# A change to a kernel

A Trainium2 kernel in Tile. Each change is traced through the code before it is run; then its result is given, and at the end why.

## The inputs

From the reference program:

~~~python
D_MODEL = 2048
BATCH = 1
SEQ = 256
DEPTH = 2
DEC_BATCH = 1
DEC_SEQ = 64
PAST_LEN = 256
CHUNK = 64
HEAD_DIM = 128
A_HEADS = 8
A_KV_HEADS = 2
A_GROUP = A_HEADS // A_KV_HEADS
WINDOW = 128
B_HEADS = 8
B_PAST_CHUNKS = 8
B_BAND_PAST = B_PAST_CHUNKS * CHUNK
REL_CLIP = 128
C_HEADS = 16
C_Q_RANK = 768
C_KV_RANK = 512
C_NOPE = 128
C_ROPE = 64
C_V = 128
Q_BLOCK = 128
D_FF = 4 * D_MODEL
PLE_DIM = 256
ROPE_THETA = 10000.0
LN_EPS = 1e-5
RMS_EPS = 1e-6
NEG_INF = -1e30
DEEPNORM_ALPHA = (2 * DEPTH) ** 0.25
DEEPNORM_BETA = (8 * DEPTH) ** -0.25
N_AB_LAYERS = (DEPTH + 1) // 2
N_C_LAYERS = DEPTH // 2
A_Q_W = A_HEADS * HEAD_DIM
A_KV_W = A_KV_HEADS * HEAD_DIM
B_W = B_HEADS * HEAD_DIM
AB_IN_W = A_Q_W + 2 * A_KV_W + 3 * B_W
AB_MIX_W = A_Q_W + B_W
C_IN_W = C_Q_RANK + C_KV_RANK + C_ROPE
kernel_name = 'chunk_streaming_hybrid_swa_band_mla'
~~~

The reference program's inputs, by name, type and shape:

~~~text
x_prompt: float32 [1, 256, 2048]
x_sample: float32 [1, 64, 2048]
cache_a_k: float32 [1, 1, 128, 2, 128]
cache_a_v: float32 [1, 1, 128, 2, 128]
cache_b_k: float32 [1, 1, 256, 8, 128]
cache_b_v: float32 [1, 1, 256, 8, 128]
cache_c_kv: float32 [1, 1, 256, 512]
cache_c_krope: float32 [1, 1, 256, 64]
p_prompt: float32 [2, 1, 256, 256]
p_sample: float32 [2, 1, 64, 256]
w_in_ab: float32 [1, 2048, 4608]
sinks_a: float32 [1, 8]
rel_bias_b: float32 [1, 8, 257]
w_out_ab: float32 [1, 2048, 2048]
w_in_c: float32 [1, 2048, 1344]
g_q_c: float32 [1, 768]
w_q_b_c: float32 [1, 768, 3072]
g_kv_c: float32 [1, 512]
w_kv_b_c: float32 [1, 512, 4096]
w_out_c: float32 [1, 2048, 2048]
ln1_g: float32 [2, 2048]
ln1_b: float32 [2, 2048]
ln2_g: float32 [2, 2048]
ln2_b: float32 [2, 2048]
w_mlp_up: float32 [2, 2048, 8192]
w_mlp_down: float32 [2, 8192, 2048]
w_ple_gate: float32 [2, 2048, 2048]
b_ple_gate: float32 [2, 2048]
w_ple: float32 [2, 256, 2048]
~~~

## The kernel

This version passes the check below. Parts that the changes do not touch are left out, as marked.

~~~python
import math
from contextlib import ExitStack
import numpy as _np
import concourse.bass as bass
import concourse.tile as tile
from concourse import mybir
from concourse._compat import with_exitstack
from concourse.masks import make_identity
import concourse._compat as _compat
def _warn_once_fixed(msg, *args, **kwargs):
    kwargs.pop("level", None)
_compat.warn_once_per_call_stack = _warn_once_fixed
# ... lines 13 to 23 left out
D = 2048
KT = 16
TP = 256
TS = 64
T = TP + TS
# ... lines 29 to 43 left out
NAUX = 3
NPT = 2
NBP = 3
FS = 2
FO = 1
def f32(ap):
    return ap.bitcast(F32)
class Sched:
    def __init__(self):
        self.now = 0.0
        self.ready = 0.0
# ... lines 55 to 63 left out
    def defer(self, gen):
        t = [self.now, gen, 0, False]
        self.prio.append(t)
        self.step(t)
# ... lines 68 to 78 left out
        keep, self.ready = self.ready, max(t[0], self.now)
# ... lines 80 to 94 left out
    def op(self, eng, ns):
        ready = self.ready - 200 if self.last == (eng, self.ready) else self.ready
        t = max(self.clock.get(eng, 0.0), self.now, ready) + ns
        self.clock[eng] = t
        self.ready = t + 200
        self.last = (eng, self.ready)
    def tick(self, n=1, m=2):
        self.launch()
        for q, k in ((self.prio, m), (self.tasks, n)):
            for t in list(q):
                if k <= 0:
                    break
                if t[0] <= self.now and not t[3]:
                    k -= self.step(t)
    def until(self, cond):
        while not cond():
            if self.units and self.active < self.limit and not self.prio:
                self.next_launch = self.now
                self.units[0] = (self.now, self.units[0][1])
                self.launch()
            t = min((t for t in self.prio + self.tasks if not t[3]), key=lambda t: t[0])
            self.now = max(self.now, t[0])
# ... lines 117 to 121 left out
class Engine:
    def __init__(self, sch, eng, name, each, fixed):
        self.sch, self.eng, self.name, self.each, self.fixed = sch, eng, name, each, fixed
    def __getattr__(self, op):
        f = getattr(self.eng, op)
        if op == "dma_start":
            self.sch.clock[self.name] = max(self.sch.clock.get(self.name, 0.0), self.sch.now) + 1050
# ... lines 129 to 139 left out
class Weights:
    def __init__(self, k):
# ... lines 142 to 144 left out
        self.cur = -1
# ... lines 146 to 149 left out
        self.spl = {}
        self.hi_end = []
        self.hold = False
        self.lag = 0
    def plan(self, key, w, r0, nrows, c0, ncols, nk):
        kts = nrows // 128
        assert kts % nk == 0, (key, kts, nk, ncols)
# ... lines 157 to 162 stand in the diff
        self.units.append((key, a, nk, ncols))
        step = max(1, SLICE // ncols)
        for k0 in range(0, nk, step):
            self.slices.append((i, k0, min(nk, k0 + step)))
    def dma(self):
        i = self.ndma
        key, a, nk, nc_ = self.units[i]
# ... lines 170 to 177 left out
    def hi(self):
# ... lines 179 to 181 left out
        if k0 == 0:
            key, a, nk, nc_ = self.units[i]
            self.spl[i] = self.k.splp.tile([128, 2, nk, nc_], F32R, name=f"ws{i}", tag="spl")
        sch = self.k.sch
        keep, sch.ready = sch.ready, sch.now
        self.k.S.activation(out=self.spl[i][:, 0, k0:k1], in_=self.raw[i][:, k0:k1], func=AF.Copy)
        self.nhi += 1
        self.hi_end.append(sch.clock["s"] + 70)
        sch.ready = keep
    def lo(self):
# ... lines 192 to 194 left out
        r, s = self.raw[i], self.spl[i]
        sch = self.k.sch
        keep, sch.ready = sch.ready, self.hi_end[self.nlo]
        self.k.V.tensor_tensor(out=s[:, 1, k0:k1], in0=r[:, k0:k1], in1=f32(s[:, 0, k0:k1]), op=ALU.subtract)
        self.nlo += 1
        sch.ready = keep
        if k1 == self.units[i][2]:
            del self.raw[i]
    def pump(self, n=1):
        if not self.hold:
            for _ in range(n):
                if self.nhi < len(self.slices) and self.slices[self.nhi][0] < self.cur + NSPL - self.lag:
                    self.hi()
                if self.nlo < self.nhi - 1 or (self.nlo < self.nhi and (
                        self.nhi == len(self.slices) or self.slices[self.nhi][0] >= self.cur + NSPL - self.lag)):
                    self.lo()
        lim = self.slices[self.nlo][0] if self.nlo < len(self.slices) else len(self.units)
        while self.ndma < min(len(self.units), lim + NRAW):
            self.dma()
    def split_next(self):
        if self.nlo < len(self.slices) and self.slices[self.nlo][0] < self.cur + NSPL:
            self.lo()
    def late(self):
        return self.nlo < len(self.slices) and self.slices[self.nlo][0] < self.cur + NSPL - 2
# ... lines 219 to 225 stand in the diff
        while self.nlo < len(self.slices):
            i, k0, k1 = self.slices[self.nlo]
            if i > self.cur or (i == self.cur and k0 > kk):
                break
            self.lo()
class K:
    pass
@with_exitstack
def trunk_kernel(ctx: ExitStack, tc: tile.TileContext, a, o):
# ... lines 235 to 241 left out
    k.splp = pool("spl", NSPL)
# ... lines 243 to 246 left out
    psum = pool("psum", 8 - NAUX, space=bass.MemoryType.PSUM)
    paux = pool("paux", NAUX, space=bass.MemoryType.PSUM)
    dram = pool("dram", 1, space=bass.MemoryType.DRAM)
    ctx.enter_context(tc.manual_schedule())
    ctx.enter_context(nc.allow_non_contiguous_dma(reason="parameter rows and bias band"))
    sch = Sched()
    V, S = Engine(sch, nc.vector, "v", 1.05, 70), Engine(sch, nc.scalar, "s", 0.85, 100)
    P, G = nc.tensor, Engine(sch, nc.gpsimd, "g", 2.4, 70)
    k.V, k.S, k.sch = V, S, sch
    ws = Weights(k)
# ... lines 257 to 264 left out
    def tmp():
        return tmps.tile([128, T], F32, name=nm("t"), tag="t")
    def sm():
        return small.tile([128, 16], F32, name=nm("st"), tag="st")
    def bank():
        return psum.tile([128, 512], F32, name=nm("mm"), tag="mm")
    held = {"ax": 0, "pt": 0, "bp": 0}
    def aux():
        sch.until(lambda: held["ax"] < NAUX)
        held["ax"] += 1
        return paux.tile([128, 512], F32, name=nm("ax"), tag="ax")
    rel = []
    def take_aux():
        while held["ax"] >= NAUX or (rel and held["ax"] + 1 >= NAUX and sch.now < rel[-1]):
            yield WAIT
        return aux()
    def free(n="ax"):
        held[n] -= 1
        if n == "ax":
            rel.append(sch.ready + BMARGIN)
    def copy(out, in_):
        S.activation(out=out, in_=in_, func=AF.Copy)
    def split(hi, lo, src):
        S.activation(out=hi, in_=src, func=AF.Copy)
        V.tensor_tensor(out=lo, in0=src, in1=f32(hi), op=ALU.subtract)
    def split_y(hi, lo, src):
        S.activation(out=hi, in_=src, func=AF.Copy)
        yield
        V.tensor_tensor(out=lo, in0=src, in1=f32(hi), op=ALU.subtract)
    def split_2(p_, s_, src):
# ... lines 295 to 297 left out
        V.tensor_tensor(out=p_[:, 1], in0=src[:, 0:256], in1=f32(p_[:, 0]), op=ALU.subtract)
        V.tensor_tensor(out=s_[:, 1], in0=src[:, 256:320], in1=f32(s_[:, 0]), op=ALU.subtract)
    def split_f(hi, lo, src):
        yield from split_y(hi, lo, src)
        free()
    def mm3(out, wh, wl, xh, xl, start, stop, n):
        P.matmul(out, wh, xh, start=start, stop=False)
        P.matmul(out, wh, xl, start=False, stop=False)
        P.matmul(out, wl, xh, start=False, stop=stop)
        sch.now += 3 * max(53 if n == 64 else 107, n / 2.4 + 2)
        sch.ready = max(sch.ready, sch.now + 200)
    def mm2(out, x2, xh, wh, wl, start, stop, n):
        a_, b_ = (out, x2, wh), (out[:64], xh, wl)
        for i, (o_, l_, r_) in enumerate((b_, a_) if stop else (a_, b_)):
            P.matmul(o_, l_, r_, start=start and i == 0, stop=stop and i == 1)
        sch.now += 2 * max(107, n / 2.4 + 2)
        sch.ready = max(sch.ready, sch.now + 200)
    def transpose(out, in_, n=128):
        P.transpose(out, in_, ident if n == 128 else ident[:n, :n])
        sch.now += 107
        sch.ready = max(sch.ready, sch.now + 200)
    win, wout_ab = a["w_in_ab"][0], a["w_out_ab"][0]
    winc, wqb, wkvb, wout_c = a["w_in_c"][0], a["w_q_b_c"][0], a["w_kv_b_c"][0], a["w_out_c"][0]
    def plan_ple(i, g):
# ... lines 322 to 328 stand in the diff
                    for m in range(4):
                        ws.plan(f"dn{i}{c}{g}", a["w_mlp_down"][i], c * 1024, 1024, g * 512 + m * 128, 128, 8)
                else:
# ... lines 332 to 338 stand in the diff
            else:
                ws.plan(f"gate{i}{g}", a["w_ple_gate"][i], 0, D, g * 512, 512, 2)
    ws.plan("akv", win, 0, 256, 1024, 512, 1)
    ws.plan("akv", win, 256, D - 256, 1024, 512, 2)
    ws.plan("aq0", win, 0, D, 0, 512, 2)
    class Round:
        pass
    def pieces(key, c0, c1):
        for kt in range(0, KT, 2):
            blk = []
            for kk in range(2):
                av = bass.AP(tensor=win.tensor, offset=win.offset + (kt + kk) * 128 * 4608 + c0,
                             ap=[[4608, 128], [c1 - c0, 2], [1, 256]])
                blk.append((lambda t, kk=kk: t[:, kk].rearrange("p (a c) -> p a c", a=2), av))
            ws.unit(key, blk, 2, 512)
# ... lines 354 to 372 left out
    ws.plan("ckv", winc, 0, D, 768, 512, 2)
    for kt in range(0, KT, 2):
        blk = []
        for kk in range(2):
            rows = winc[(kt + kk) * 128:(kt + kk + 1) * 128]
            blk += [(lambda t, kk=kk: t[:, kk, 0:64], rows[:, 1280:1344]),
                    (lambda t, kk=kk: t[:, kk, 64:128], rows[:, 1280:1344]),
                    (lambda t, kk=kk: t[:, kk, 128:512], rows[:, 0:384])]
        ws.unit("ckr", blk, 2, 512)
    ws.plan("cq", winc, 0, D, 384, 384, 2)
    for pr in range(8):
        if pr == 0:
            ws.plan(f"kvb{pr}", wkvb, 0, 512, pr * 512, 512, 2)
        for i in range(3):
            blk = []
            for kk in range(2):
                rows = wqb[(2 * i + kk) * 128:(2 * i + kk + 1) * 128, pr * 384:(pr + 1) * 384]
                rows = rows.rearrange("p (h c) -> p h c", h=2)
                blk.append((lambda t, kk=kk: t[:, kk, 0:256].rearrange("p (h c) -> p h c", h=2), rows[:, :, 0:128]))
                blk.append((lambda t, kk=kk: t[:, kk, 256:384].rearrange("p (h c) -> p h c", h=2), rows[:, :, 128:192]))
            ws.unit(f"qb{pr}", blk, 2, 384)
# ... lines 394 to 405 left out
            ws.plan(f"oc8{g}", wout_c, 1024, 1024, g * 512, 512, 2)
    plan_ple(1, 0)
    plan_ple(1, 1)
    plan_mlp(1)
    xnat = {}
    def load_x(ch):
# ... lines 412 to 417 stand in the diff
    ident = const.tile([128, 128], F32, name="ident")
    make_identity(nc, ident)
    load_x(0)
    ws.dma()
    ws.dma()
    ws.dma()
# ... lines 424 to 427 left out
    for i, n in enumerate(("ln1_g", "ln1_b", "ln2_g", "ln2_b")):
        G.dma_start(out=pc0[i * 32:(i + 1) * 32], in_=a[n].rearrange("l (m p) -> (l m) p", p=128))
    G.dma_start(out=pc1[0:32], in_=a["b_ple_gate"].rearrange("l (m p) -> (l m) p", p=128))
    G.dma_start(out=pc1[32:38], in_=a["g_q_c"].rearrange("l (m p) -> (l m) p", p=128))
    G.dma_start(out=pc1[38:42], in_=a["g_kv_c"].rearrange("l (m p) -> (l m) p", p=128))
# ... lines 433 to 435 left out
    def pcol(n, i, m):
        c = PCI[n] + i * 16 + m
        return PC[:, c:c + 1]
# ... lines 439 to 444 left out
    G.dma_start(out=sink[:, 0:8], in_=bass.AP(tensor=sa.tensor, offset=sa.offset, ap=[[0, 128], [1, 8]]))
    def params():
        ax = yield from take_aux()
        transpose(ax[:, 0:128], pc0)
        transpose(ax[:, 128:170], pc1[:42], 42)
        copy(PC, ax[:, :170])
        free()
# ... lines 452 to 457 left out
    def bias_rows():
# ... lines 459 to 463 left out
        G.dma_start(out=ext1, in_=e[:8])
        yield 6000
        G.dma_start(out=ext, in_=ext1[:][:, None, :].to_broadcast([8, 128, 512]))
        yield
    def load_bias(h):
# ... lines 469 to 472 left out
        G.memset(t[0:64, 320:384], NEG)
# ... lines 474 to 481 left out
    def group(key, nm_, rhs, done, kts=KT, m_outer=False, need=None):
        for m in range(nm_ if m_outer else 1):
            ms = [m] if m_outer else range(nm_)
            ps = {}
            i = 0
            while i < kts:
                if need:
                    need(i)
                w, nk = ws.take(key)
                for kk in range(nk):
                    if need and kk:
                        need(i)
                    ws.need(kk)
                    if not m_outer or kk in (4, 6):
                        ws.pump(2 if ws.late() and not m_outer else 1)
                    x = rhs(i)
                    if need and i == 0 and not m_outer:
                        for mm in ms:
                            ps[mm] = bank()
                        for u, v, z in ((0, 0, True), (1, 0, False), (0, 1, False)):
                            for mm in ms:
                                P.matmul(ps[mm][:, :T], w[:, u, kk, mm * 128:(mm + 1) * 128], x[:, v], start=z, stop=False)
                                sch.now += 136
                        i += 1
                        continue
                    for mm in ms:
                        if i == 0:
                            ps[mm] = bank()
                        c = slice(0, 128) if m_outer else slice(mm * 128, (mm + 1) * 128)
                        mm3(ps[mm][:, :T], w[:, 0, kk, c], w[:, 1, kk, c], x[:, 0], x[:, 1], i == 0, i == kts - 1, T)
                        if i == kts - 1:
                            sch.ready = sch.now + 200
                            r = done(mm, ps[mm])
                            if r is not None:
# ... lines 516 to 521 stand in the diff
            G.tensor_tensor(out=u[b:b + w], in0=src[b + w:b + 2 * w], in1=tab[b + w:b + 2 * w, 1], op=ALU.mult)
            G.tensor_tensor(out=u[b + w:b + 2 * w], in0=src[b:b + w], in1=tab[b:b + w, 1], op=ALU.mult)
        end = sch.ready
        sch.ready = sch.now
        V.tensor_tensor(out=dst, in0=src, in1=tab[:, 0], op=ALU.mult)
        sch.ready = max(sch.ready, end)
        yield
        V.tensor_tensor(out=dst, in0=dst, in1=u, op=ALU.add)
    def colsum(dst, c, src, w):
        for j, q in enumerate((0, 107, 213)):
            P.matmul(dst[:107, c + j:c + j + 1], src[:, q:q + 107], ones[:, w:w + 1], start=True, stop=True)
            sch.now += 89
        sch.ready = max(sch.ready, sch.now + 200)
# ... lines 535 to 537 left out
    def rsqrt(st, vc, n, o_):
        v, y, z = st[:, vc:vc + n], st[:, o_:o_ + n], st[:, o_ + n:o_ + 2 * n]
        S.activation(out=z, in_=v, func=AF.Sqrt)
        V.reciprocal(y, z)
        V.tensor_tensor(out=z, in0=y, in1=y, op=ALU.mult)
        V.scalar_tensor_tensor(out=z, in0=z, scalar=-0.5, in1=v, op0=ALU.mult, op1=ALU.mult)
        V.scalar_tensor_tensor(out=y, in0=z, scalar=1.5, in1=y, op0=ALU.add, op1=ALU.mult)
# ... lines 545 to 548 left out
    def soft_exp(hd, ax, p, st, M, regs, sk, bias=None):
        sc, n = hd.scale, len(regs)
        if hd.kind == "B":
            for i, (c0, c1, b0) in enumerate(regs):
                V.scalar_tensor_tensor(out=p[:M, c0:c1], in0=ax[:M, c0:c1], scalar=sc,
                                       in1=bias[:M, b0:b0 + c1 - c0], op0=ALU.mult, op1=ALU.add)
            for i, (c0, c1, b0) in enumerate(regs):
                V.tensor_reduce(out=st[:M, i:i + 1], in_=p[:M, c0:c1], op=ALU.max, axis=AX.X, negate=True)
            free()
            yield
            for i, (c0, c1, b0) in enumerate(regs):
                S.activation(out=p[:M, c0:c1], in_=p[:M, c0:c1], func=AF.Exp, bias=st[:M, i:i + 1],
                             accum_out=st[:M, 2 + i:3 + i])
            return
        for i, (c0, c1, b0) in enumerate(regs):
            V.tensor_reduce(out=st[:M, 4 + i:5 + i], in_=ax[:M, c0:c1], op=ALU.max, axis=AX.X, negate=True)
# ... lines 565 to 569 left out
        for i, (c0, c1, b0) in enumerate(regs):
            S.activation(out=p[:M, c0:c1], in_=ax[:M, c0:c1], func=AF.Exp, scale=sc, bias=st[:M, i:i + 1],
                         accum_out=st[:M, 2 + i:3 + i])
        free()
        if sk is not None:
            S.activation(out=st[:M, 6:6 + n], in_=st[:M, 0:n], func=AF.Exp, bias=sink[:M, sk:sk + 1])
    def soft_norm(p, st, M, regs, sk):
        n = len(regs)
        if sk is not None:
            V.tensor_tensor(out=st[:M, 2:2 + n], in0=st[:M, 2:2 + n], in1=st[:M, 6:6 + n], op=ALU.add)
        V.reciprocal(st[:M, 4:4 + n], st[:M, 2:2 + n])
        for i, (c0, c1, b0) in enumerate(regs):
            V.tensor_scalar(p[:M, c0:c1], p[:M, c0:c1], st[:M, 4 + i:5 + i], None, op0=ALU.mult)
    def scores(out, parts, n):
        for i, pt_ in enumerate(parts):
            if len(pt_) == 2:
# ... lines 586 to 594 stand in the diff
        ax = yield from take_aux()
        cut = lambda f, a_, b_: (lambda x: f(x)[:, a_:b_])
        scores(ax[:, 0:128], [(*w, cut(q, 0, 128), cut(kk, 0, 128)) for *w, q, kk in hd.pp], 128)
        scores(ax[:, 128:384], [(*w, cut(q, 128, 256), cut(kk, 0, 256)) for *w, q, kk in hd.pp], 256)
        yield
        if hd.kind != "B":
            V.memset(ax[0:64, 64:128], NEG)
# ... lines 602 to 612 left out
        while held["pt"] >= NPT or held["ax"] >= NAUX:
            yield WAIT
        ax = aux()
# ... lines 616 to 622 left out
        ax = yield from take_aux()
        v0, v1 = hd.vn
        a_, b_ = slice(0, 256), slice(256, 384)
        P.matmul(ax[:, 0:256], v0(0), pt[:, 0, a_], start=True, stop=False)
        mm3(ax[:, 128:256], v1(0), v1(1), pt[:, 0, b_], pt[:, 1, b_], False, False, 128)
        P.matmul(ax[:, 0:256], v0(0), pt[:, 1, a_], start=False, stop=False)
        P.matmul(ax[:, 0:256], v0(1), pt[:, 0, a_], start=False, stop=True)
        sch.now += 321
        sch.ready = max(sch.ready, sch.now + 200)
        free("pt")
# ... lines 633 to 637 left out
        if hd.kind == "B":
            free("bp")
    def att_sample(hds):
# ... lines 641 to 643 left out
        ax = yield from take_aux()
        if kind == "A":
            scores(ax[:, 0:W], hd.sp, W)
        else:
            for h in hds:
                for u, v in ((0, 0), (0, 1), (1, 0)):
                    last = kind == "B" and h is hds[1] and u
                    P.matmul(ax[:, 0:W], h.sq(u), h.sk(v), start=h is hd and u + v == 0, stop=bool(last))
# ... lines 652 to 671 left out
        ax = aux()
# ... lines 673 to 680 left out
        ax = yield from take_aux()
# ... lines 682 to 690 left out
        c0 = 0
        if kind != "A":
            c0 = 256
# ... lines 694 to 709 left out
        if kind == "B":
            free("bp")
        free()
# ... lines 713 to 720 left out
    def new_vs():
        v = slot_hl(256)
        G.memset(f32(v[64:128]), 0.0)
        return v
    def new_qz():
        z = slots.tile([128, 2, 2, 128], F32R, name=nm("qz"), tag="s")
        G.memset(f32(z[:, :, 0, 64:128]), 0.0)
        G.memset(f32(z[:, :, 1, 0:64]), 0.0)
        return z
    def nat_stage():
        return slot_f((128, 2, 256)), slot_f((128, 256))
    def nat_k(src, hh, stg, win_):
        sp, ss = stg
        ax = yield from take_aux()
        for j in range(2):
            if j or not win_:
                transpose(ax[:, j * 128:(j + 1) * 128], src[:, j * 128:(j + 1) * 128])
        transpose(ax[:64, 256:384], src[:, 256:320])
        c = slice(hh * 128, hh * 128 + 128)
        j0 = 1 if win_ else 0
        yield
        copy(sp[:, j0:2, c], ax[:, j0 * 128:256].rearrange("p (j d) -> p j d", d=128))
        V.tensor_copy(ss[:64, c], ax[:64, 256:384])
        free()
    def nat_v(src, hh, stg, vn, vs, win_):
        sp, ss = stg
        c = slice(hh * 128, hh * 128 + 128)
        ax = yield from take_aux()
# ... lines 749 to 755 left out
        V.tensor_tensor(out=vn[:, 1, 0:256], in0=ax[:, 0:256], in1=f32(vn[:, 0, 0:256]), op=ALU.subtract)
        V.tensor_tensor(out=vs[:64, 1, c], in0=ax[:64, 256:384], in1=f32(vs[:64, 0, c]), op=ALU.subtract)
        j0 = 1 if win_ else 0
        V.tensor_copy(sp[:, j0:2, c], ax[:, j0 * 128:256].rearrange("p (j d) -> p j d", d=128))
        copy(ss[:64, c], ax[:64, 256:384])
        free()
    xT = [None] * KT
    xq = []
    def trans_x(kt):
        ch, c = divmod(kt, 4)
        ax = aux() if kt % 2 else bank()
# ... lines 767 to 773 stand in the diff
    def x_ready(i):
        if i in (2, 5):
            load_x(2 if i == 2 else 3)
        if i == 6:
            nc.sync.dma_start(out=ropeA, in_=a["ropeA"])
        while len(xq) < min(i + 3, KT):
            trans_x(len(xq))
            n = len(xq)
            for j in (n - 2, n - 1) if n == KT else (n - 2,):
                if j >= 0 and xT[j] is None:
                    x, ax = xq[j]
                    V.tensor_tensor(out=x[:, 1], in0=ax[:, :T], in1=f32(x[:, 0]), op=ALU.subtract)
                    if j % 2:
                        free()
# ... lines 788 to 798 left out
    def a_cache():
# ... lines 800 to 803 left out
        ax = yield from take_aux()
# ... lines 805 to 811 left out
        for h in range(2):
            V.tensor_tensor(out=kpA[h][:, 1, :128], in0=ax[:, h * 128:(h + 1) * 128], in1=f32(kpA[h][:, 0, :128]),
                            op=ALU.subtract)
        free()
        vpA[0] = slot_hl(256)
        split(vpA[0][:, 0], vpA[0][:, 1], cv)
        G.dma_start(out=o["sak"][0, 0, 0:64].rearrange("t h d -> t (h d)"), in_=ck[64:128])
        G.dma_start(out=o["sav"][0, 0, 0:64].rearrange("t h d -> t (h d)"), in_=cv[64:128])
        yield
    def a_nat():
        ks, vs_ = nat_stage(), nat_stage()
# ... lines 823 to 826 left out
        for h in range(2):
            yield from nat_k(kfA[:, h], h, ks, True)
            yield
        yield
        for (sp, ss), p_, s_ in ((ks, "pak", "sak"), (vs_, "pav", "sav")):
# ... lines 832 to 857 left out
        def f(m, ps):
            h = g * 4 + m
            hd = Head()
            hd.kind, hd.h, hd.scale, hd.npast = "A", h, SC, 128
            kv = h // 4
            tr = slot_f()
            t, r = tr[:, 0], tr[:, 1]
            copy(t, ps[:, :T])
            yield
            yield from rope(t, ropeA, r, 64)
            yield
            q = slot_hl(256)
            if h % 2 == 0:
                qsA[h // 2] = slot_hl(128)
            qs = qsA[h // 2]
            c = slice(h % 2 * 64, h % 2 * 64 + 64)
            S.activation(out=q[:, 0], in_=r[:, 0:256], func=AF.Copy)
            S.activation(out=qs[:, 0, c], in_=r[:, 256:320], func=AF.Copy)
            yield
            V.tensor_tensor(out=q[:, 1], in0=r[:, 0:256], in1=f32(q[:, 0]), op=ALU.subtract)
            V.tensor_tensor(out=qs[:, 1, c], in0=r[:, 256:320], in1=f32(qs[:, 0, c]), op=ALU.subtract)
            kn, vn, vs_, cc = kA[kv], vA[kv], vsA[0], slice(kv * 128, (kv + 1) * 128)
            hd.pp = [(lambda x: q[:, x], lambda x: kn[:, x, 0:256])]
            hd.sp = [(lambda x: qs[:, x], lambda x: kpA[kv][:, x])]
            hd.vn = [lambda x: vn[:, x, 0:128], lambda x: vn[:, x, 128:256]]
            hd.vs = [lambda x: vpA[0][:, x, cc], lambda x: vs_[:, x, cc]]
            Ah[h] = hd
            while "ok" not in natA:
                yield WAIT
            if h % 2:
                while Ah[h - 1] is None:
                    yield WAIT
                launch(Ah[h - 1:h + 1])
# ... lines 891 to 917 left out
        R.ready = True
# ... lines 919 to 946 left out
        for (sp, ss), p_, s_ in ((ks, "pbk", "sbk"), (vs_, "pbv", "sbv")):
# ... lines 948 to 952 left out
        R.r, R.kp, R.vp, R.vn, R.vs, R.ready, R.qz = r, [None] * 2, [None] * 2, [None] * 2, None, False, None
# ... lines 954 to 1003 left out
    sch.gap = 3000.0
# ... lines 1005 to 1016 left out
    sch.gap = 3500.0
# ... lines 1018 to 1020 left out
        L = LNState()
        L.d = [None] * KT
        L.slot = {}
        L.npre = L.nfirst = L.nsum = 0
        L.own = {}
# ... lines 1026 to 1040 left out
        L.own[name] = True
# ... lines 1042 to 1051 left out
        V.tensor_tensor(out=L.d[m], in0=L.d[m], in1=ps[:, :T], op=ALU.add)
# ... lines 1053 to 1065 left out
        V.scalar_tensor_tensor(out=d, in0=f32(x[:, 1]), scalar=ALPHA, in1=ps[:, :T], op0=ALU.mult, op1=ALU.add)
        yield
        V.scalar_tensor_tensor(out=d, in0=f32(x[:, 0]), scalar=ALPHA, in1=d, op0=ALU.mult, op1=ALU.add)
    def ln_first(L, m):
        yield
        t = tmp()
        S.activation(out=t, in_=L.d[m], func=AF.Square)
        yield
        ln_add(L, "sq", t, G)
        L.nfirst += 1
    def ln_mid(L):
        ax = yield from take_aux()
# ... lines 1078 to 1080 left out
        free()
        yield
        ax = yield from take_aux()
        tokbcast(ax, st, 0)
        L.cb = tmp()
        copy(L.cb, ax[:, :T])
        free()
        yield
        for m in range(16):
            if m < 4:
                V.tensor_tensor(out=L.d[m], in0=L.d[m], in1=L.cb, op=ALU.subtract)
                sch.defer(ln_first(L, m))
# ... lines 1093 to 1099 left out
        L.mid = True
    def ln_finish(L, gname, bname, li, fill):
        sq15 = tmp()
        S.activation(out=sq15, in_=L.d[15], func=AF.Square)
        ws.hold = True
# ... lines 1105 to 1107 left out
        fill.pop(0)()
        fill.pop(0)()
        st = sm()[:107]
        ax = aux()
        colsum(ax, 0, L.ds, 0)
        colsum(ax, 3, L.sq, 0)
        ws.split_next()
        V.tensor_copy(st[:, 0:6], ax[:107, 0:6])
        free()
        V.tensor_tensor(out=st[:, 6:9], in0=st[:, 0:3], in1=st[:, 0:3], op=ALU.mult)
        V.scalar_tensor_tensor(out=st[:, 3:6], in0=st[:, 3:6], scalar=LN_EPS, in1=st[:, 6:9],
                               op0=ALU.add, op1=ALU.subtract)
        rsqrt(st, 3, 3, 6)
        fill.pop(0)()
        db = aux()
        tokbcast(db, st, 0)
        dbs = tmp()
        copy(dbs, db[:, :T])
# ... lines 1126 to 1143 stand in the diff
        def apply_lo(m):
            x, t, sch.ready = hi[m]
            V.scalar_tensor_tensor(out=x[:, 1], in0=t, scalar=pcol(bname, li, m), in1=f32(x[:, 0]),
# ... lines 1147 to 1174 stand in the diff
            ax = yield from take_aux()
# ... lines 1176 to 1182 stand in the diff
            yield
    def ple_fill(i, g, pt_):
        w = []
        def one(m):
            def f():
                if m == 0:
                    w.append(ws.take(f"ple{i}{g}")[0])
                mt = g * 4 + m
                ps = bank()
                for kk in range(2):
                    c = slice(m * 128, (m + 1) * 128)
                    mm3(ps[:, :T], w[0][:, 0, kk, c], w[0][:, 1, kk, c], pt_[kk][:, 0], pt_[kk][:, 1],
                        kk == 0, kk == 1, T)
                if mt % 2 == 0:
                    ple[mt // 2] = slot_f()
                copy(ple[mt // 2][:, mt % 2], ps[:, :T])
            return f
        return [one(m) for m in range(4)]
    def mlp(i, x, need, pt_, last):
        L = ln_new()
        def pre(m):
            V.tensor_tensor(out=L.d[m], in0=L.d[m], in1=L.cb, op=ALU.subtract)
        def first(m, ps):
            V.tensor_tensor(out=L.d[m], in0=L.d[m], in1=ps[:, :T], op=ALU.add)
        def h_need(h):
            def f(j):
                sch.until(lambda: h[j] is not None)
            return f
        L.pre, L.first = pre, first
# ... lines 1212 to 1220 stand in the diff
                    t = slot_hl()
# ... lines 1222 to 1229 stand in the diff
                    if c == 0:
                        return resid(ln_tile(L, mt), x[mt], ps)
                    elif c < 7:
                        V.tensor_tensor(out=L.d[mt], in0=L.d[mt], in1=ps[:, :T], op=ALU.add)
                    else:
                        return ln_done(L, mt, ps)
                return f
            for g in range(4):
                if c == 7 and g == 3:
                    S.preload_act_table(AF.Sqrt)
                group(f"dn{i}{c}{g}", 4, lambda j: h[j], dn_done(g), kts=8, m_outer=c == 7 and g == 3,
                      need=h_need(h) if g == 0 else None)
        x2, need2 = ln_finish(L, "ln2_g", "ln2_b", i, ple_fill(i, 2, pt_) + ple_fill(i, 3, pt_))
        y = [None] * KT
        ystg = {}
        xs = {}
        def sums():
            for m in range(12, KT):
# ... lines 1248 to 1257 stand in the diff
                    V.tensor_tensor(out=s, in0=s, in1=xs[mt], op=ALU.add)
                else:
                    V.tensor_tensor(out=s, in0=s, in1=f32(x2[mt][:, 1]), op=ALU.add)
                    V.tensor_tensor(out=s, in0=s, in1=f32(x2[mt][:, 0]), op=ALU.add)
                yield
                if not last:
                    t = slot_hl()
                    yield from split_y(t[:, 0], t[:, 1], s)
                    y[mt] = t
                    return
# ... lines 1268 to 1273 stand in the diff
                    yield
                    n = 128 if m_last(g) else 256
                    c0 = (mt + 1) * 128 - n
                    q = nc.sync if m_last(g) else G
                    q.dma_start(out=o["yp"][0, :, c0:c0 + n].rearrange("(t p) c -> p t c", p=128), in_=sp[:, :, :n])
                    q.dma_start(out=o["ys"][0, :, c0:c0 + n], in_=ss[:64, :n])
# ... lines 1280 to 1290 stand in the diff
            sch.until(lambda: heads[i] is not None and heads[i].left == 0)
        return f
    L = ln_new()
    def pre_ab(m):
        V.tensor_tensor(out=L.d[m], in0=L.d[m], in1=L.cb, op=ALU.subtract)
    def first_ab(m, ps):
        V.tensor_tensor(out=L.d[m], in0=L.d[m], in1=ps[:, :T], op=ALU.add)
    L.pre, L.first = pre_ab, first_ab
    def oa_done(g):
        def f(m, ps):
            mt = g * 4 + m
            yield from resid(ln_tile(L, mt), xT[mt], ps)
            xT[mt] = None
# ... lines 1304 to 1306 left out
    for g in range(4):
        group(f"oa{g}", 4, lambda i: Ah[i].out, oa_done(g), kts=8, need=out_need(Ah) if g == 0 else None)
# ... lines 1309 to 1311 left out
    for g in range(4):
# ... lines 1313 to 1315 left out
        group(f"ob{g}", 4, lambda i: Ah[8 + i].out, ob_done(g), kts=8, m_outer=g == 3,
              need=out_need(Ah[8:]) if g == 0 else None)
    x1, need = ln_finish(L, "ln1_g", "ln1_b", 0, ple_fill(0, 0, p0) + ple_fill(0, 1, p0))
    x3 = mlp(0, x1, need, p0, False)
# ... lines 1320 to 1347 left out
        ax = yield from take_aux()
# ... lines 1349 to 1361 left out
    def rms_fin(raw, sq, n, w, gname, dst, keep):
        st = sm()[:107]
        ax = yield from take_aux()
        colsum(ax, 0, sq, w)
        V.tensor_scalar(st[:, 0:3], ax[:107, 0:3], RMS_EPS, None, op0=ALU.add)
        free()
        rsqrt(st, 0, 3, 3)
        yield
        ax = yield from take_aux()
        tokbcast(ax, st, 3)
        rb = tmp()
        copy(rb, ax[:, :T])
        free()
        yield
        for m in range(n):
            V.scalar_tensor_tensor(out=raw[m], in0=raw[m], scalar=pcol(gname, 0, m), in1=rb, op0=ALU.mult,
                                   op1=ALU.mult)
            if keep:
# ... lines 1380 to 1384 left out
                copy(Cs.new[:, m, 0:64], f32(z[:, 0]))
                copy(Cs.new[:, m, 64:128], f32(z[:, 1]))
# ... lines 1387 to 1391 left out
        if keep:
            for j in range(3):
                ax = yield from take_aux()
                c0, n_ = j * 128, 128 if j < 2 else 64
                for m in range(4):
                    transpose(ax[:n_, m * 128:(m + 1) * 128], raw[m][:, c0:c0 + n_])
                sg = slot_f((128, 512))
                yield
                copy(sg[:n_], ax[:n_])
                free()
                yield
                d = o["pckv"][0, 0, c0:c0 + 128] if j < 2 else o["sckv"][0, 0]
                G.dma_start(out=d, in_=sg[:n_])
                yield
    def sumsq(sq, m, src):
        if m == 0:
            sq.append(tmp())
            S.activation(out=sq[0], in_=src, func=AF.Square)
        else:
            t = tmp()
            S.activation(out=t, in_=src, func=AF.Square)
            yield
            V.tensor_tensor(out=sq[0], in0=sq[0], in1=t, op=ALU.add)
    sqk, sqq = [], []
    rawk = [slot_f() for _ in range(2)]
    rawq = [slot_f() for _ in range(3)]
# ... lines 1418 to 1429 stand in the diff
        G.dma_start(out=o["sckr"][0, 0], in_=sg[:64, 2])
        yield
    def ckv_done(m, ps):
        r = rawk[m // 2][:, m % 2]
        copy(r, ps[:, :T])
        yield
# ... lines 1436 to 1440 left out
    def ckr_done(m, ps):
# ... lines 1442 to 1444 left out
        t = tmp()
        copy(t, ps[:, :T])
        yield
        yield from rope(t, ropeC, krf, 32)
        yield
        Cs.kr = slot_hl(256)
        yield from split_2(Cs.kr, c_rot()[:, :, 256:320], krf)
        sch.add(kr_nat(), 4000)
    def cq_done(m, ps):
        r = rawq[m // 2][:, m % 2]
        copy(r, ps[:, :T])
# ... lines 1456 to 1458 left out
        if m == 5:
            yield
            sch.tasks.insert(0, [sch.now, rms_fin(Cs.qraw, sqq[0], 6, 3, "gq", Cs.cq, False), 1, False])
    sch.add(c_past(), 0)
    group("ckv", 4, lambda i: x3[i], ckv_done)
    group("ckr", 4, lambda i: x3[i], ckr_done)
    group("cq", 3, lambda i: x3[i], lambda m, ps: cq_done(3 + m, ps))
    sch.until(lambda: all(c is not None for c in Cs.ckv) and Cs.past)
    LC = ln_new()
    def residual():
        for m in range(KT):
            d = ln_tile(LC, m)
            G.tensor_tensor(out=d, in0=f32(x3[m][:, 0]), in1=f32(x3[m][:, 1]), op=ALU.add)
# ... lines 1472 to 1493 left out
        V.tensor_tensor(out=u, in0=u, in1=ps[:64, :256], op=ALU.add)
        yield
        yield from split_y(vs_[:64, 0], vs_[:64, 1], u)
    def ready(hd):
# ... lines 1498 to 1507 left out
    def kvb(pr):
        heads = Ch[2 * pr:2 * pr + 2]
        ws.lag = 1
        ws.take(f"kvb{pr}")
        w0 = ws.spl[ws.cur]
        ws.need(1)
        w1, _ = ws.take(f"kvb{pr}")
# ... lines 1515 to 1519 left out
        for j in range(5):
            if j % 2 == 0:
                ps = bank()
            o_ = ps[:, (j % 2) * 256:(j % 2) * 256 + 256]
            for i in range(4):
                src = Cs.ckvp[i] if j > 1 else Cs.ckv[i]
                c0 = (0, 128, 0, 128)[j % 4]
# ... lines 1527 to 1556 left out
        ws.lag = 0
    def qb(pr):
        q = {}
        def done(m, ps):
            if m < 2:
                if m == 0:
                    q["z"] = new_qz()
                q[m] = slot_hl(256)
                yield from split_2(q[m], q["z"][:, :, m, m * 64:m * 64 + 64], ps)
                return
            t = tmp()
            copy(t, ps[:, :T])
            yield
            r = tmp()
            yield from rope(t, ropeC, r, 32)
            yield
            qr = slots.tile([128, 640], F32R, name=nm("qr"), tag="s")
            a_, b_ = slice(0, 64), slice(64, 128)
            S.activation(out=qr[a_, 0:320], in_=r[a_], func=AF.Copy)
            S.activation(out=qr[b_, 384:640], in_=r[b_, 0:256], func=AF.Copy)
            S.activation(out=qr[b_, 320:384], in_=r[b_, 256:320], func=AF.Copy)
            yield
            V.tensor_tensor(out=qr[b_, 0:320], in0=r[a_], in1=f32(qr[a_, 0:320]), op=ALU.subtract)
            V.tensor_tensor(out=qr[a_, 384:640], in0=r[b_, 0:256], in1=f32(qr[b_, 384:640]), op=ALU.subtract)
            V.tensor_tensor(out=qr[a_, 320:384], in0=r[b_, 256:320], in1=f32(qr[b_, 320:384]), op=ALU.subtract)
            for h in range(2):
                hd = Ch[2 * pr + h]
                qn, rows = q[h], (a_, b_)[h]
                pc = slice(384 * h, 384 * h + 256)
                hd.pp = [(lambda x, qn=qn: qn[:, x, 0:256], lambda x, hd=hd: hd.kn[:, x]),
                         (rows, lambda x, pc=pc: qr[:, pc], lambda x: Cs.kr[:, x])]
                hd.sq = lambda x, h=h: q["z"][:, x, h]
                hd.rq = lambda: qr[:, 256:384]
                ready(hd)
# ... lines 1591 to 1593 left out
            def f(m, ps):
                d = LC.d[g * 4 + m]
                if h0 == 0:
                    V.scalar_tensor_tensor(out=d, in0=d, scalar=ALPHA, in1=ps[:, :T], op0=ALU.mult, op1=ALU.add)
                else:
                    V.tensor_tensor(out=d, in0=d, in1=ps[:, :T], op=ALU.add)
# ... lines 1600 to 1606 left out
    sch.gap = 3100.0
# ... lines 1608 to 1621 left out
        V.tensor_tensor(out=LC.d[m], in0=LC.d[m], in1=LC.cb, op=ALU.subtract)
    def first_c(m, ps):
        V.tensor_tensor(out=LC.d[m], in0=LC.d[m], in1=ps[:, :T], op=ALU.add)
# ... lines 1625 to 1628 left out
    for g in range(4):
# ... lines 1630 to 1632 left out
        group(f"oc8{g}", 4, lambda i: Ch[8 + i].out, oc2_done(g), kts=8, m_outer=g == 3,
              need=out_need(Ch[8:]) if g == 0 else None)
    x1, need = ln_finish(LC, "ln1_g", "ln1_b", 1, ple_fill(1, 0, p1) + ple_fill(1, 1, p1))
# ... lines 1636 to 1649 left out
def _rope_table(d):
# ... lines 1651 to 1654 left out
    rows = _np.arange(128)
# ... lines 1656 to 1680 left out
~~~

## The check

Each version is built for the chip and then run in the instruction-level simulator with its race detector on. The run must end, and the outputs must be finite and agree with the reference within bounds. A version can fail by a data race, a semaphore race, a deadlock, NaN or inf, wrong values, a read of memory that it has not written, or a refusal by the build. The simulator fills memory that was never written with NaN and refuses most reads of bytes that still belong to an earlier tile. Tile gives a tile its slot at its first write; tiles of one tag take their slots in the order in which the code first writes them, while other ready work may be reordered; a deadlock over slots is found when the kernel is built.

## Change 1, to the kernel above

~~~diff
--- before.py
+++ after.py
@@ -157,6 +157,11 @@
         for i in range(kts // nk):
             a = w[r0 + i * nk * 128:r0 + (i + 1) * nk * 128, c0:c0 + ncols]
             self.unit(key, a.rearrange("(k p) c -> p k c", p=128), nk, ncols)
+    def plan_pair(self, key, w, c0):
+        for r in range(0, D, 256):
+            for h in range(2):
+                a = w[r:r + 256, c0 + h * 512:c0 + (h + 1) * 512]
+                self.unit(key, a.rearrange("(k p) c -> p k c", p=128), 2, 512)
     def unit(self, key, a, nk, ncols):
         assert nk * ncols <= UNIT
         i = len(self.units)
@@ -219,7 +224,7 @@
     def take(self, key):
         self.cur += 1
         assert self.units[self.cur][0] == key, (self.units[self.cur][0], key)
-        self.spl.pop(self.cur - 1, None)
+        self.spl.pop(self.cur - 1 - self.lag, None)
         self.need(0)
         return self.spl[self.cur], self.units[self.cur][2]
     def need(self, kk):
@@ -322,7 +327,9 @@
         ws.plan(f"ple{i}{g}", a["w_ple"][i], 0, 256, g * 512, 512, 2)
     def plan_mlp(i):
         for c in range(8):
-            for g in range(2):
+            if c == 0:
+                ws.plan_pair(f"up{i}0", a["w_mlp_up"][i], 0)
+            for g in range(2 if c else 0):
                 ws.plan(f"up{i}{c}{g}", a["w_mlp_up"][i], 0, D, c * 1024 + g * 512, 512, 2)
             for g in range(4):
                 if c == 7 and g == 3:
@@ -332,7 +339,8 @@
                     ws.plan(f"dn{i}{c}{g}", a["w_mlp_down"][i], c * 1024, 1024, g * 512, 512, 2)
         plan_ple(i, 2)
         plan_ple(i, 3)
-        for g in range(4):
+        ws.plan_pair(f"gate{i}0", a["w_ple_gate"][i], 0)
+        for g in range(2, 4):
             if i == 1 and g == 3:
                 for m in range(4):
                     ws.plan(f"gate{i}{g}", a["w_ple_gate"][i], 0, D, g * 512 + m * 128, 128, 8)
@@ -412,6 +420,8 @@
         for j in range(3):
             t = slot_f((128, 512))
             n = 128 if j < 2 else 64
+            if j == 2:
+                G.memset(t[64:], 0.0)
             src = a["x_prompt"][0, j * 128:(j + 1) * 128] if j < 2 else a["x_sample"][0]
             nc.sync.dma_start(out=t[:n], in_=src[:, ch * 512:(ch + 1) * 512])
             xnat[ch, j] = t
@@ -516,6 +526,43 @@
                                 sch.defer(r)
                         sch.tick()
                     i += 1
+    def group8(key, rhs, done, need):
+        ps = []
+        ws.lag = 1
+        for i in range(KT):
+            need(i)
+            kk = i % 2
+            if kk == 0:
+                ws.take(key)
+                w0 = ws.spl[ws.cur]
+                w1, _ = ws.take(key)
+            ws.need(kk)
+            ws.pump(2)
+            x = rhs(i)
+            w = lambda u, mm: (w0, w1)[mm // 4][:, u, kk, mm % 4 * 128:mm % 4 * 128 + 128]
+            if i == 0:
+                ps = [bank() for _ in range(8 - NAUX)] + [aux() for _ in range(NAUX)]
+                for u, v in ((0, 0), (0, 1), (1, 0)):
+                    for mm in range(8):
+                        P.matmul(ps[mm][:, :T], w(u, mm), x[:, v], start=u + v == 0, stop=False)
+                        sch.now += 147
+                sch.tick()
+                ws.pump(1)
+                continue
+            for mm in range(8):
+                o_ = ps[mm][:, :T]
+                P.matmul(o_, w(0, mm), x[:, 0], start=False, stop=False)
+                P.matmul(o_, w(1, mm), x[:, 0], start=False, stop=False)
+                P.matmul(o_, w(0, mm), x[:, 1], start=False, stop=i == KT - 1)
+                sch.now += 441
+                sch.ready = max(sch.ready, sch.now + 200)
+                if i == KT - 1:
+                    sch.ready = sch.now + 200
+                    sch.defer(done(mm, ps[mm], mm >= 8 - NAUX))
+                if mm == 3:
+                    ws.pump(1)
+                sch.tick()
+        ws.lag = 0
     def rope(src, tab, dst, w):
         u = tmp()
         for b in range(0, 128, 2 * w):
@@ -586,9 +633,9 @@
                 q, kk = pt_
                 mm3(out, q(0), q(1), kk(0), kk(1), i == 0, i == len(parts) - 1, n)
                 continue
-            rows, q, kk = pt_
+            q, kk = pt_[1:]
             P.matmul(out, q(0), kk(0), start=i == 0, stop=False)
-            P.matmul(out, q(0)[rows], kk(1)[rows], start=False, stop=i == len(parts) - 1)
+            P.matmul(out, q(0), kk(1), start=False, stop=i == len(parts) - 1)
             sch.now += 2 * max(107, n / 2.4 + 2)
             sch.ready = max(sch.ready, sch.now + 200)
     def att_prompt(hd):
@@ -767,7 +814,7 @@
         cs = slice(c * 128, (c + 1) * 128)
         transpose(ax[:, 0:128], xnat[ch, 0][:, cs])
         transpose(ax[:, 128:256], xnat[ch, 1][:, cs])
-        transpose(ax[:, 256:320], xnat[ch, 2][:64, cs], 64)
+        transpose(ax[:, 256:384], xnat[ch, 2][:, cs])
         x = slot_hl()
         S.activation(out=x[:, 0], in_=ax[:, :T], func=AF.Copy)
         xq.append((x, ax))
@@ -1126,18 +1173,23 @@
         out = [None] * KT
         for m in range(2):
             V.tensor_tensor(out=L.d[m], in0=L.d[m], in1=db[:, :T], op=ALU.subtract)
-        for m in range(2, KT):
-            G.tensor_tensor(out=L.d[m], in0=L.d[m], in1=dbs, op=ALU.subtract)
+        free()
         fill.pop(0)()
         rb = aux()
         tokbcast(rb, st, 6)
+        rbs = tmp()
         hi = []
         def apply_hi():
             m = len(hi)
             t = tmp()
             sch.ready = sch.now
-            V.scalar_tensor_tensor(out=t, in0=L.d[m], scalar=pcol(gname, li, m), in1=rb[:, :T],
+            if m > 1:
+                V.tensor_tensor(out=L.d[m], in0=L.d[m], in1=dbs, op=ALU.subtract)
+            V.scalar_tensor_tensor(out=t, in0=L.d[m], scalar=pcol(gname, li, m), in1=rbs if m > 1 else rb[:, :T],
                                    op0=ALU.mult, op1=ALU.mult)
+            if m == 1:
+                copy(rbs, rb[:, :T])
+                free()
             x = slot_hl()
             S.activation(out=x[:, 0], in_=t, func=AF.Identity, bias=pcol(bname, li, m))
             hi.append((x, t, sch.ready))
@@ -1147,28 +1199,26 @@
                                    op0=ALU.add, op1=ALU.subtract)
             out[m] = x
             L.d[m] = None
-            if m == KT - 1:
-                free()
-                free()
         apply_hi()
         apply_hi()
         apply_lo(0)
         fill.pop(0)()
         fill.pop(0)()
-        apply_hi()
+        ws.split_next()
+        fill.pop(0)()
+        fill.pop(0)()
         ws.hold = False
         def need(i):
             while out[min(i + 1, KT - 1)] is None:
                 if len(hi) < KT:
                     apply_hi()
                 apply_lo(next(j for j in range(KT) if out[j] is None))
-            if fill and i % FS == FO:
-                fill.pop(0)()
         return out, need
     ple = {}
     def ple_prep(i, pt_):
         tp, ts = slot_f((128, 2, 256)), slot_f((128, 256))
         nc.sync.dma_start(out=tp, in_=a["p_prompt"][i, 0].rearrange("(t p) c -> p t c", p=128))
+        G.memset(ts[64:], 0.0)
         nc.sync.dma_start(out=ts[:64], in_=a["p_sample"][i, 0])
         yield 8000
         for c in range(2):
@@ -1176,7 +1226,7 @@
             cs = slice(c * 128, (c + 1) * 128)
             transpose(ax[:, 0:128], tp[:, 0, cs])
             transpose(ax[:, 128:256], tp[:, 1, cs])
-            transpose(ax[:, 256:320], ts[:64, cs], 64)
+            transpose(ax[:, 256:384], ts[:, cs])
             x = slot_hl()
             yield from split_f(x[:, 0], x[:, 1], ax[:, :T])
             pt_.append(x)
@@ -1212,9 +1262,11 @@
         for c in range(8):
             h = [None] * 8
             def up_done(g):
-                def f(m, ps):
+                def f(m, ps, ax=False):
                     r = tmp()
                     S.activation(out=r, in_=ps[:, :T], func=AF.Relu)
+                    if ax:
+                        free()
                     yield
                     V.tensor_tensor(out=r, in0=r, in1=r, op=ALU.mult)
                     yield
@@ -1222,8 +1274,10 @@
                     yield from split_y(t[:, 0], t[:, 1], r)
                     h[g * 4 + m] = t
                 return f
-            for g in range(2):
-                group(f"up{i}{c}{g}", 4, lambda j: x[j], up_done(g), need=need if c == 0 and g == 0 else None)
+            if c == 0:
+                group8(f"up{i}0", lambda j: x[j], up_done(0), need)
+            for g in range(2 if c else 0):
+                group(f"up{i}{c}{g}", 4, lambda j: x[j], up_done(g))
             def dn_done(g):
                 def f(m, ps):
                     mt = g * 4 + m
@@ -1248,10 +1302,12 @@
                 xs[m] = tmp()
                 G.tensor_tensor(out=xs[m], in0=f32(x2[m][:, 0]), in1=f32(x2[m][:, 1]), op=ALU.add)
         def gate_done(g):
-            def f(m, ps):
+            def f(m, ps, ax=False):
                 mt = g * 4 + m
                 s = tmp()
                 S.activation(out=s, in_=ps[:, :T], func=AF.Sigmoid, bias=pcol("bg", i, mt))
+                if ax:
+                    free()
                 yield
                 V.tensor_tensor(out=s, in0=s, in1=ple[mt // 2][:, mt % 2], op=ALU.mult)
                 if mt in xs:
@@ -1268,6 +1324,8 @@
                 if m_last(g) or mt % 2 == 0:
                     ystg[0] = nat_stage()
                 w = 0 if m_last(g) else mt % 2
+                if mt < 8:
+                    yield 500 + 1000 * mt
                 yield from nat_k(s, w, ystg[0], False)
                 if m_last(g) or mt % 2:
                     sp, ss = ystg[0]
@@ -1280,11 +1338,11 @@
             return f
         def m_last(g):
             return last and g == 3
-        for g in range(4):
+        group8(f"gate{i}0", lambda j: x2[j], gate_done(0), need2)
+        for g in range(2, 4):
             if m_last(g):
                 sums()
-            group(f"gate{i}{g}", 4, lambda j: x2[j], gate_done(g), need=need2 if g == 0 else None,
-                  m_outer=m_last(g))
+            group(f"gate{i}{g}", 4, lambda j: x2[j], gate_done(g), m_outer=m_last(g))
         return y
     def out_need(heads):
         def f(i):
@@ -1418,12 +1476,12 @@
     krf = slot_f((128, T))
     def kr_nat():
         ax = yield from take_aux()
-        transpose(ax[:, 0:64], krf[0:64, 0:128], 64)
-        transpose(ax[:, 64:128], krf[0:64, 128:256], 64)
-        transpose(ax[:64, 128:192], krf[0:64, 256:320], 64)
+        transpose(ax[:, 0:128], krf[:, 0:128])
+        transpose(ax[:, 128:256], krf[:, 128:256])
+        transpose(ax[:64, 256:384], krf[:, 256:320])
         sg = slot_f((128, 3, 64))
-        copy(sg[:, 0:2], ax[:, 0:128].rearrange("p (t e) -> p t e", t=2))
-        copy(sg[:64, 2], ax[:64, 128:192])
+        copy(sg[:, 0:2], ax[:, 0:256].rearrange("p (t e) -> p t e", t=2)[:, :, 0:64])
+        copy(sg[:64, 2], ax[:64, 256:320])
         free()
         yield
         G.dma_start(out=o["pckr"][0, 0].rearrange("(t p) e -> p t e", p=128), in_=sg[:, 0:2])
~~~

### Trace

1. Hunks in order.
   - `plan_pair`: 16 units of `[128,2,512]`, two column halves per 256 rows.
   - `take`: pops `cur - 1 - self.lag`.
   - `plan_mlp`: pair plans for `up{i}0` and `gate{i}0`.
   - `load_x`: memset of `t[64:]`.
   - `group8`: 5 banks of tag "mm" and 3 of tag "ax".
   - `scores`: the row slices are dropped.
   - `trans_x` and `ple_prep`: full 128-row transposes.
   - `ln_finish`: `dbs` is subtracted on `V`, a new `rbs` tmp, earlier `free()` calls, all fills popped inside.
   - `mlp`: `up_done` and `gate_done` take `ax`; `group8` is called for up c=0 and for gate.
   - `gate_done`: `if mt < 8: yield 500 + 1000 * mt` before `nat_k`.
   - `kr_nat`: full transposes.

2. Unit order. `plan_pair` emits r=0 h=0, r=0 h=1, r=256 h=0, and so on: 8 x 2 = 16 units. `group8` takes two units at i=0, 2, ..., 14, also 16. `(w0, w1)[mm // 4]` picks the column half and `kk = i % 2` the row block. Key assertions agree, since gate g=2,3 are planned after the pair and run after it.

3. Does the changed pop lose or clobber a split tile? With units a and a+1 in use, the second `take` pops a-1, so `spl[a]` stays while `need` calls `lo()` on its second slice. Under `lag = 1`, `pump` admits units below cur+NSPL-1, so the newest reuses the slot of cur-2, whose matmuls are already emitted. When lag returns to 0 a dictionary entry remains; it is only a Python reference, and `xq` similarly keeps every `ax` tile. Closed.

4. PSUM in `group8`. `8 - NAUX` = 5 plus 3 makes 8 banks. `ps[mm]` starts only at u+v=0 and i=0, one group per bank, so no `start` clears another group's bits (the Trainium skill's PSUM page ties that clear to the whole bank and the quadrants written). The last stop is `i == KT - 1`. `aux()` runs `sch.until(lambda: held["ax"] < NAUX)`. Are db and rb returned first? `db`: `free()` follows the two `V` subtractions. `rb`: `free()` sits in `if m == 1` of `apply_hi`, called twice before `group8`. Both returned. At the end `sch.defer(done(..., True))` steps the generator at once, so the activation and `free()` precede the first yield.

5. `ln_finish` pops. Printed calls are 2, 1, 1, 2, 2 = 8, and the two `ple_fill` lists hold 8 entries. Lines 1105 to 1107 are left out and are not guessed at. `rbs` is written at m=1 by `copy`, after the m=1 read of `rb`, and is first read at m=2. `dbs` is written before. Each `L.d[m]` is adjusted on `V` just before its use.

6. Full transposes. `t[64:]` is zeroed and `t[:n]` is loaded with n=64, so all 128 rows are written before `xnat[ch, 2][:, cs]` is read; columns 256:384 lie inside the bank and `:T` reads 320 of 384. `ts` likewise. In `kr_nat`, `krf[:, 256:320]` gives output `[64,128]`, and `rope` writes all of `krf`. `ckr` loads the 64 columns twice, so rows 64 to 127 repeat rows 0 to 63 and columns 0:64 are the wanted half.

7. `scores`. For head 0, `qr[:, 0:256]` holds hi in rows 0:64 and lo in rows 64:128. Against the duplicated `kr` lo the extra product is lo times lo, which only completes the sum. Head 1 is mirrored. No wrong value.

8. The gate delay, in the layer where `last` is true. Code order: `ystg[0] = nat_stage()` for even mt, then `w = ... mt % 2`, then `yield 500 + 1000 * mt`, then `yield from nat_k(s, w, ystg[0], False)`. Question: does `ystg[0]`, one cell shared by all eight generators, still name the same pair after the delay? It is evaluated after the yield, and again in `sp, ss = ystg[0]`.

9. Times by the code's own clocks. Each generator puts three `V` ops of 1.05 x 320 + 70 = 406 ns (one multiply, two adds; `xs` is empty for mt < 8), so successive generators reach the stage line about 1.2 µs apart, more when `lo()` slices share `V`. Take 1.5 µs: mt=0 sets A at 0, mt=2 sets B at 3.0, mt=4 sets C at 6.0, mt=6 sets D at 9.0. Resumptions: mt=0 at 0.5 uses A; mt=1 at 1.5+1.5 = 3.0 is a tie between A and B; mt=2 at 3.0+2.5 = 5.5 uses B; mt=3 at 4.5+3.5 = 8.0 uses C; mt=4 at 6.0+4.5 = 10.5 uses D; mt=7 at 18 uses D.

10. Follow mt=3. `nat_k` with hh=1 writes only columns 128:256 of C. Then mt is odd, n = 256, c0 = 256, and `q.dma_start(..., in_=sp[:, :, :n])` reads columns 0:256 of C. Columns 0:128 would be mt=4's, but that generator has not resumed, and when it does it finds D. So the DMA reads bytes that no instruction wrote under this tile, in a recycled slot of tag "s".

11. Does another spacing escape? At 1.22 µs, mt=1 resumes at 2.72 with B set at 2.44: it fills B's half 1 and its DMA reads B's half 0, which mt=2 (about 4.9) has not written. At wider spacing, with mt=1 safe, mt=3's 3.5 µs delay must fall inside one gap to mt=4 to escape. The per-task spacing would have to exceed 3.5 µs. The body of `step` is left out, but `yield 6000` and `yield 8000` elsewhere are used as delays. Before the change nothing separated the assignment from the argument evaluation.

12. Weighing. Steps 2 to 7 leave no fault in the pair scheme or the transposes. Step 10 leaves a store of a half-written staging tile: tracked dependencies cannot help, because no write precedes the read. The simulator should refuse those bytes before any value comparison. Had the half been written by a wrong head, the result would be wrong values, a less likely ending. Forecast: failure by reading memory not written for this tile.

Verdict before the run: it reads memory that it has not written, or goes out of bounds (chance of passing: 10 in 100).

### Result

The version read memory that it had not written, or went out of bounds.

~~~text
RuntimeError: Attempt to read data for sbuf tensor sf2002_30684 (id: 2680) accessed memory that's potentially conflicting with
  - hl1571_21299 (line 267, id: 1922)
~~~

## Trying a fix

Step 10 found it: `sf2002_30684` (id 2680) is likely a staging tile whose half was never written; `hl1571_21299` (id 1922, line 267) likely held those bytes before. Keeping each generator's pair through its delay, and storing only after the even half is written, supplies the cure.

~~~diff
--- before.py
+++ after.py
@@ -1325,9 +1325,13 @@
                     ystg[0] = nat_stage()
                 w = 0 if m_last(g) else mt % 2
+                stg = ystg[0]
                 if mt < 8:
                     yield 500 + 1000 * mt
-                yield from nat_k(s, w, ystg[0], False)
+                yield from nat_k(s, w, stg, False)
+                ystg["half", mt] = True
                 if m_last(g) or mt % 2:
-                    sp, ss = ystg[0]
+                    while not m_last(g) and ("half", mt - 1) not in ystg:
+                        yield WAIT
+                    sp, ss = stg
                     yield
                     n = 128 if m_last(g) else 256
~~~

Both halves now go to the pair chosen before the delay, and the store is emitted only after the even head's writes. The wait holds no aux bank, so the even generator can proceed. No tile is added. Risks left are the order in which the generators reach the stage line, slot pressure under tags "s" and "t" during the delays, and a second fault hidden behind this refusal. These weigh less than the cured lines. Chance of passing: 77 in 100.

The patched version passed the check.

The pass confirms that the unwritten read is gone with the delay kept; the patched version was not run on a chip. By the code, keeping `stg` through the delay stops a later generator from replacing the pair. The `("half", mt - 1)` wait adds a guarantee that the even half is traced before the store; the need for the wait is not proven. The part of the body of `step` that is left out decides how `WAIT` is polled.

## Why change 1 failed

The deciding rule, that the simulator refuses most reads of bytes that still belong to an earlier tile, a store's source here, comes from the stated check and the message. In the passing kernel no yield stood between the assignment to `ystg[0]` and the evaluation of the argument, so each generator handed `nat_k` the pair current at its own stage line. A chip would be harmed as well: by the code, the store sends stale bytes to `yp` or `ys`.

The trace in hindsight. The forecast was right, and steps 8 to 10 decided it. The times in steps 9 and 11 rest on an assumed spacing of 1.5 or 1.22 µs and on the part of the body of `step` that is left out; the message does not say which `mt` made the store, so the choice of mt=3 or mt=1 stays open. The pass of the patched version, which differs only in the `ystg` lines and the wait for the even half, bears out that the pair was replaced or read too early, and supports steps 2 to 7 as far as the simulator goes.

To carry over. When a delay or yield is added to a generator, check each shared cell that is set before it and looked up after it, since another generator may replace the contents in between.
